# A change to a kernel

A Trainium2 kernel in raw Bass. Each change is traced through the code before it is run; then its result is given, and at the end why.

## The inputs

From the reference program:

~~~python
D_MODEL = 1024
BATCH = 1
SEQ = 256
DEPTH = 2
N_GROUPS = 4
MIX_HEADS = 4
HEAD_DIM = D_MODEL // (N_GROUPS * MIX_HEADS)
GROUP_WIDTH = MIX_HEADS * HEAD_DIM
MIX_WIDTH = N_GROUPS * GROUP_WIDTH
Q_BLOCK = 128
MLSTM_CHUNK = 64
MLSTM_CONV = 4
NSA_CMP_BLOCK = 32
NSA_CMP_STRIDE = 16
NSA_SEL_BLOCK = 64
NSA_N_SEL = 16
NSA_WINDOW = 512
NUM_BUCKETS = 32
MAX_DISTANCE = 128
D_FF = 2816
N_EXPERTS = 8
TOP_K = 2
D_FF_EXPERT = 3584
MOE_ROW_BLOCK = 128
NORM_EPS = 1e-6
MASK_VALUE = 1e30
N_DENSE = (DEPTH + 1) // 2
N_MOE = DEPTH // 2
IN_WIDTHS = (2 * GROUP_WIDTH, GROUP_WIDTH, GROUP_WIDTH, 2 * MIX_HEADS,
             GROUP_WIDTH, GROUP_WIDTH, GROUP_WIDTH, MIX_HEADS,
             GROUP_WIDTH, GROUP_WIDTH, GROUP_WIDTH,
             GROUP_WIDTH, 6 * HEAD_DIM, 3 * MIX_HEADS)
IN_WIDTH = sum(IN_WIDTHS)
kernel_name = "hybrid_parallel_heads_mlstm_fox_sb_nsa_moe"
~~~

The reference program's inputs, by name, type and shape:

~~~text
x: float32 [1, 256, 1024]
c: float32 [1, 1024]
rel_bias: float32 [32, 4]
ada_w: float32 [2, 1024, 6144]
ada_b: float32 [2, 6144]
norm1_g: float32 [2, 1024]
norm2_g: float32 [2, 1024]
w_in: float32 [2, 1024, 3224]
w_out: float32 [2, 1024, 1024]
mlstm_conv_w: float32 [2, 4, 512]
mlstm_gate_b: float32 [2, 8]
mlstm_out_g: float32 [2, 256]
fox_f_b: float32 [2, 4]
fox_q_g: float32 [2, 64]
fox_k_g: float32 [2, 64]
nsa_q_g: float32 [2, 64]
nsa_k_g: float32 [2, 3, 64]
nsa_cmp_pos: float32 [2, 32, 64]
nsa_cmp_wk: float32 [2, 2048, 64]
nsa_cmp_wv: float32 [2, 2048, 64]
nsa_gate_b: float32 [2, 12]
ffn_wg: float32 [1, 1024, 2816]
ffn_wu: float32 [1, 1024, 2816]
ffn_wd: float32 [1, 2816, 1024]
moe_router_w: float32 [1, 1024, 8]
moe_router_b: float32 [1, 8]
moe_wg: float32 [1, 8, 1024, 3584]
moe_wu: float32 [1, 8, 1024, 3584]
moe_wd: float32 [1, 8, 3584, 1024]
~~~

## The kernel

This version passes the check below. Parts that the changes do not touch are left out, as marked.

~~~python
from contextlib import ExitStack
import concourse.bass as bass
from concourse import mybir
F32 = mybir.dt.float32
U32 = mybir.dt.uint32
ALU = mybir.AluOpType
ACT = mybir.ActivationFunctionType
AX = mybir.AxisListType
D = 1024
KC = D // 128
TT = 2
S = 256
# ... lines 13 to 50 left out
NTH = {cg: n for n, cg in enumerate(GROUPS)}
# ... lines 52 to 190 left out
            act("mix_cols", 2)
            pe("wout", 1, 0, (0, 1))
        elif s == 19:
            pe("wout", 0, 1, (0, 1, 2))
        elif s == 20:
            pe("wout", 1, 1, (0, 1))
        elif s == 21:
            pe("wout", 0, 0, (2,))
            dve("finish", 4)
            pe("wout", 1, 0, (2,))
            pe("mix_T", 3)
            dve("mix_cols", 3)
            pe("wout", 1, 1, (2,))
        if l == 0:
            for n in range(SUMS[s], SUMS[s + 1]):
                c, k = divmod(n, KC // 2)
                if c and k == 2:
                    modulated(4 + c)
                dve("ada_sum", 5 + c, 2 * k)
            if SUMS[s] < 5 * KC // 2 == SUMS[s + 1]:
                last_sum = s
            if s == last_sum + 1:
                modulated(9)
    for half, tt in ((0, 0), (1, 0), (0, 1), (1, 1)):
        if l == 1 and (half, tt) == (1, 1):
            pe("raw_T", 0)
        pe("wout", half, tt, (3,))
    return o
ORDER = [mixer_order(l) for l in range(DEPTH)]
ADA, WOUT = [("ada", c) for c in range(12)], [("wout", 0), ("wout", 1)]
WINS = [("win", c) for c in (5, 6, 0, 1, 2, 3, 4)]
SEQ = [(0,) + k for k in ADA[:4] + WINS[:2] + ADA[4:5] + WINS[2:4] + ADA[5:6] + WINS[4:5] + ADA[6:8] + WINS[5:6]
       + ADA[8:9] + WINS[6:] + ADA[9:10] + WOUT]
ADA_FFN = [(0, 10), (0, 11)] + [(1, c) for c in range(12)]
SEQ += [(0, "ffn", c) for c in range(21)]
SEQ += [(1,) + k for k in WINS + WOUT]
AT = {k: n for n, k in enumerate(SEQ)}
ADA_AFTER = {AT[(0, "ffn", 0)] + 3 * (n // 2) + (5 if n % 2 else 3): n for n in range(len(ADA_FFN))}
PRE = RING - 1
FILLED = [sum(n % PRE == s for n in range(len(SEQ))) if s < PRE else 0 for s in range(RING)]
FREED = FILLED[:PRE] + [1]
assert LOADS % RING == 0
class Step:
    def __init__(self, w, tile, y, loads, rounds, first, last, begin, end):
        self.w, self.tile, self.y, self.loads, self.rounds = w, tile, y, loads, rounds
        self.first, self.last, self.begin, self.end = first, last, begin, end
        self.slots = [n % (PRE if rounds is None else RING) for n in loads]
def dense_steps():
    return [Step(w, tt, 2 * tt, [AT[(0, "ffn", 3 * u + p)] for p in range(3)], None, tt == 0, tt == TT - 1, u == 0, u == 6)
            for u, (_, w) in enumerate(FF_UNITS) for tt in range(TT)]
def expert_steps(rounds):
    return [Step(w, 0, 0, [3 * u + p + SHIFT for p in range(3)], rounds, True, True, u == 0, u == 6)
            for u, (_, w) in enumerate(FE_UNITS)]
TEAMS = (((0, 0, 96), (1, 96, 128)), ((2, 0, 128),), ((3, 0, 96), (4, 96, 128)), ((5, 0, 128),), ((6, 0, 64), (7, 64, 128)))
SLOT_RANK, SLOT_CAP = (2, 7, 0, 3, 6, 1, 4, 5), (96, 32, 128, 96, 32, 128, 64, 64)
SPANS = ((0, 4), (2048, 3))
PIECES = 4
RAW_BANKS = ((0, 1), (2, 5))
TILE_BANKS = {1: ((0, 1), (2, 3)), 2: ((0, 1), (4, 5))}
def nth_group(l, n):
    return (1, 0)[n] if l == 1 and n < 2 else n
class Stage:
    def __init__(self, team, s, at):
        self.team, self.s, self.at = team, s, at
        self.f0, self.units = SPANS[s]
        self.first, self.last = s == 0, s == len(SPANS) - 1
        self.members = range(len(TEAMS[team]))
        width = min(32 if (c1 - c0) % 64 else c1 - c0 for _, c0, c1 in TEAMS[team])
        self.lanes = [(m, a, a + width) for m, (_, c0, c1) in enumerate(TEAMS[team]) for a in range(c0, c1, width)]
        self.last_lane = [max(n for n, lane in enumerate(self.lanes) if lane[0] == m) for m in self.members]
        self.load = {}
STAGES = []
for _teams in ((0, 1), (2, 3), (4,)):
    for _s in range(len(SPANS)):
        for _t in _teams:
            STAGES.append(Stage(_t, _s, sum(st.units for st in STAGES)))
for _j, _st in enumerate(STAGES):
    _st.begin = _j == 0 or STAGES[_j - 1].team != _st.team
    _st.end = _j == len(STAGES) - 1 or STAGES[_j + 1].team != _st.team
    _st.run = sum(b.end for b in STAGES[:_j])
# ... lines 271 to 279 stand in the diff
        for m in st.members:
            st.load[part, piece, m] = len(MOE_LOADS)
            MOE_LOADS.append((st, part, piece, m))
    for j in range(len(STAGES) + 1):
        if j < len(STAGES):
            for part in range(2):
                for piece in range(PIECES):
                    add(STAGES[j], part, piece)
        if j:
            for unit in range(STAGES[j - 1].units):
                add(STAGES[j - 1], 2, unit)
_list_loads()
ROUND0, SHIFT = divmod(len(MOE_LOADS), RING)
class Ordered:
    def __init__(self, eng, own):
        self.eng, self.own, self.n, self.base = eng, own, {}, {}
    def __call__(self, ins, sem=None):
        sem = self.own if sem is None else sem
        key = id(sem)
        self.n[key] = self.n.get(key, 0) + 1
        ins.then_inc(sem, 1)
        self.eng.wait_ge(sem, self.n[key] + self.base.get(key, 0))
    def also(self, sem):
        self.n[id(sem)] = self.n.get(id(sem), 0) + 1
        self.eng.sem_inc(sem, 1)
def program(nc, t, out):
    ctx = ExitStack()
    with ctx:
        def sb(name, shape, dt=F32):
            return ctx.enter_context(nc.sbuf_tensor(name, shape, dt))
        def sem(name):
            return ctx.enter_context(nc.semaphore(name))
        ring = sb("ring", [128, RING, SLOT])
        wide = sb("wide", [128, 512])
        x = sb("x_res", [128, TT, D])
        xn = sb("x_norm", [128, TT, D])
        mix = xn
        hT = sb("h_T", [128, KC, S])
        const = sb("const", [128, CONST_W])
        par = sb("par", [128, DEPTH, PAR_W])
        bias = sb("rel_bias_tiles", [128, H, 384])
        biasc = sb("rel_bias_cmp", [128, TT * H, NCMP])
        table = sb("table", [32, H])
        onehot, future = (hT[0:p, 2 * k:2 * k + 2, :].rearrange("p a n -> p (a n)") for k, p in enumerate((32, H)))
        negm = sb("neg_m_run", [H, S])
        ccol = sb("c_col", [128, KC])
        cond = sb("cond", [128, KC])
        acc = sb("ada_acc", [128, 2, 512])
        modc = sb("mod_cols", [128, 48])
        scaleA = sb("mod_scale", [128, 2, KC])
        gate = sb("gate_rows", [128, 2, D])
        cmp_region = sb("cmp_region", [128, 32 * DH])
        cmpw = cmp_region[:, :].rearrange("p (a j d) -> p a j d", a=2, d=DH)
        nT = cmp_region[:, 0:4 * S].rearrange("p (v n) -> p v n", n=S)
        pcT = cmp_region[:, 6 * S:7 * S].rearrange("p (t n) -> p t n", t=TT)
        small = sb("small", [128, 64])
        ss = sb("sumsq", [128, 40])
        rs = sb("rstd", [128, 40])
        prob = sb("prob", [128, 2, 384])
        probT = sb("prob_T", [128, 2, 384])
        probs = [prob[:, 0, :], prob[:, 1, :]]
        probTs = [probT[:, 0, :], probT[:, 1, :]]
        pf, pTf = (a[:, :, :].rearrange("p a n -> p (a n)") for a in (prob, probT))
        graw, gz = wide[0:48, 0:S], wide[0:8, S:2 * S]
        gl, ig0, nmrow = pTf[0:8, 0:S], pTf[0:H, S:2 * S], pTf[0:H, 2 * S:3 * S]
        ucap = pf[0:H, 2 * S:3 * S]
        reverse = pf[:, 384:512]
        wgate = pf[:, 0:KC * 48].rearrange("p (k n) -> p k n", k=KC)
        cumf = sb("cum_logf", [8, S])
        gcol = sb("gate_cols", [128, TT, 16])
        expnm = sb("exp_neg_m", [128, TT, H])
        ng = sb("nsa_gates", [128, TT, 16])
        qk_region = sb("m_s_region", [128, 4 * (3 + S)])
        qkraw = qk_region[:, :].rearrange("p (a n) -> p a n", a=4)
        sT = qk_region[:, 0:4 * S].rearrange("p (a n) -> p a n", a=4)
        hbuf = qk_region[:, 0:1024].rearrange("p (a n) -> p a n", a=2)
        mqkT = sb("m_qk_T", [128, 4, S])
        mv = sb("m_v", [128, TT, H, DH + 1])
        mo = sb("m_o", [128, TT, 256])
        spare = ring[:, PRE, :]
# ... lines 360 to 508 left out
        moe, over = ({n: sem(f"{p}_{n}") for n in (
            "g", "u", "tanh", "h", "T", "T_evac", "d", "onehot", "turned", "turn_evac", "gathered", "in_act", "in_vec",
            "y_0", "y_1", "scattered", "added") + own} for p, own in (
# ... lines 512 to 556 left out
        def _(sp):
# ... lines 558 to 580 left out
            for n, (l, kind, c) in enumerate(SEQ):
# ... lines 582 to 622 left out
            for n, (st, part, piece, m) in enumerate(MOE_LOADS):
# ... lines 624 to 658 left out
        def _(act):
# ... lines 660 to 712 left out
            def mixer(l):
# ... lines 714 to 773 left out
                def head_exps(i):
# ... lines 775 to 781 left out
                    for tt, (a, b) in enumerate(((0, 128), (128, 384))):
# ... lines 783 to 882 left out
        def _(pe):
# ... lines 884 to 949 left out
            def mixer(l):
# ... lines 951 to 1150 left out
                def mix_transposes(j):
# ... lines 1152 to 1156 left out
                    for q, k in enumerate(PAIRS_OF_K[j]):
# ... lines 1158 to 1244 left out
            def turn_picks(f, qs, count):
                pe.wait_ge(f["onehot"], count)
                for at, q in enumerate(qs):
# ... lines 1248 to 1250 left out
            def gather(f, ks, n, picks=None, turns=None, banks=(2, 7), q=0):
                if picks is not None:
                    pe.wait_ge(f["onehot"], picks)
                if turns is not None:
                    pe.wait_ge(f["turn_evac"], turns)
                per_bank = len(ks) // len(banks)
                for at, k in enumerate(ks):
# ... lines 1258 to 1262 left out
            def scatter(i, half):
                pe.wait_ge(over["y_1" if half else "y_0"], i + 1)
                pe.wait_ge(over["turn_evac"], i + 1)
                if half:
                    pe.wait_ge(over["added"], i * 2 + 1)
# ... lines 1268 to 1273 left out
            mixer(0)
            tile_transposes(1, 0)
            swiglu(ffn, dense_steps(), 0, after=lambda j: ada_reduce(*ADA_FFN[j - 1]) if 1 <= j < 13 else None)
            mixer(1)
            router(0, range(4))
            raw_transposes(1)
            router(0, range(4, KC))
            router(1, range(KC))
            pe.wait_ge(picked_ready, 1)
            for tt in range(TT):
                last = mm(ps[5][:, 0:8], ones_all, picked[:, tt, :], start=tt == 0, stop=tt == TT - 1)
            last.then_inc(counts_done, 1)
            for tt in range(TT):
                c = ps[6][:, 8 * tt:8 * tt + 8]
                mm(c, ones_all, picked[:, 0, :], start=True, stop=False)
                if tt:
                    mm(c, ones_all, picked[:, 1, :], start=False, stop=False)
                last = mm(c, cst("minus_tri"), picked[:, tt, :], start=False, stop=True)
            last.then_inc(rank_done, 1)
            pe.wait_ge(xn_act, 9)
            gather(moe, range(4), BLK, 1, banks=(7,))
            gather(moe, range(4, 8), BLK, banks=(2,))
            gather(moe, range(4), BLK, 2, banks=(0,), q=1)
            gather(moe, range(4, 8), BLK, banks=(1,), q=1)
            def moe_up(j, part, between=None):
                st = STAGES[j]
                if st.first and part == 0:
                    pe.wait_ge(moe["in_act"], st.team + 1)
                    pe.wait_ge(moe["in_vec"], st.team + 1)
                if j and part == 0:
                    pe.wait_ge(moe["h"], st.at)
                for piece in range(PIECES):
                    moe_loaded(pe, st, part, piece)
                    for unit in range(st.units):
                        if part and piece == 0:
                            pe.wait_ge(moe["t"], st.at + unit + 1)
                        b = ps[GU[unit]]
                        for k in range(2 * piece, 2 * piece + 2):
                            for n, (m, c0, c1) in enumerate(st.lanes):
                                slot = moe_slot(st, part, piece, m)
                                last = mm(b[c0:c1, :], xT[st.team % 2][:, k, c0:c1], wide_at(slot, st.units)[:, k % 2, 512 * unit:512 * unit + 512],
                                          start=k == 0, stop=k == KC - 1)
                                if piece < PIECES - 1 and unit == st.units - 1 and k % 2 and n == st.last_lane[m]:
                                    last.then_inc(ring_free[slot], 1)
                        if piece == PIECES - 1:
                            last.then_inc(moe["gu"[part]], 1)
                    if between is not None:
                        between(piece)
            def moe_turn(j, unit):
                st = STAGES[j]
                pe.wait_ge(moe["h"], st.at + unit + 1)
                if st.at + unit:
                    pe.wait_ge(moe["T_evac"], st.at + unit)
                for q in range(4):
                    last = nc.tensor.transpose(ps[6][:, 128 * q:128 * q + 128], hbufs[unit][:, q:512:4], ident)
                last.then_inc(moe["T"], 1)
            def moe_down(j):
                st = STAGES[j]
                if st.begin and st.run:
                    pe.wait_ge(moe["y_taken"], 2 * st.run)
                for unit in range(st.units):
                    moe_loaded(pe, st, 2, unit)
                    pe.wait_ge(moe["T_evac"], st.at + unit + 1)
                    end = st.end and unit == st.units - 1
                    for qs in ((0, 1), (2, 3)) if st is STAGES[-1] and end else ((0, 1, 2, 3),):
                        if qs[0]:
                            for m in st.members:
                                pe.wait_ge(ada_full[m], 16 * (len(ADA_FFN) + 1))
                        for half in range(2):
                            for q in qs:
                                for n, (m, c0, c1) in enumerate(st.lanes):
                                    slot = moe_slot(st, 2, unit, m)
                                    last = mm(ps[half][c0:c1, :], hbTs[unit][:, 128 * q + c0:128 * q + c1],
                                              down_at(slot, 512)[:, q, 512 * half:512 * half + 512],
                                              start=st.begin and unit == 0 and q == 0, stop=end and q == 3)
                                    if half and q == 3 and n == st.last_lane[m]:
                                        last.then_inc(ring_free[slot], 1)
                            if end and half == 0 and qs[-1] == 3:
                                last.then_inc(moe["d"], 1)
            def moe_scatter(team, n, bank=7):
# ... lines 1354 to 1360 stand in the diff
                   start=True, stop=True).then_inc(moe["scattered"], 1)
            def beside(j, at):
                if at == 0 and j in TURNED_IN:
                    teams = TURNED_IN[j]
                    if teams == (4,):
                        pe.wait_ge(moe["in_act"], 5)
                    turn_picks(moe, (0, 1) if len(teams) == 2 else (1,), {0: 3, 2: 5, 4: 6}[teams[0]])
                for team, n in RETURNS.get((j, at), ()):
                    moe_scatter(team, n)
                for team in range(2, len(TEAMS)):
# ... lines 1371 to 1376 stand in the diff
                        if team == 4:
                            pe.wait_ge(moe["turn_evac"], 3)
                        gather(moe, range(4, 8), BLK, banks=(7,), q=int(team == 3))
            for j in range(len(STAGES) + 1):
                def between(piece):
                    if j and piece < STAGES[j - 1].units:
                        moe_turn(j - 1, piece)
                    beside(j, piece)
                if j < len(STAGES):
                    moe_up(j, 0, between)
                    moe_up(j, 1)
                    beside(j, 4)
                else:
                    for unit in range(STAGES[-1].units):
                        moe_turn(j - 1, unit)
                if j:
                    moe_down(j - 1)
                if j < len(STAGES):
                    beside(j, 5)
            for n in range(4):
                moe_scatter(len(TEAMS) - 1, n, (7, 2, 3, 4)[n])
            pe.wait_ge(over_ready, 1)
            n_over = pe.value_load(overi[0:1, OVER:OVER + 1], min_val=0, max_val=OVER)
            with pe.If(n_over > 0):
                with pe.Fori(0, OVER) as i:
                    with pe.If(i < n_over):
                        turn_picks(over, (0,), i + 1)
                        gather(over, range(KC), BLK, i + 1, i + 1)
                        pe.wait_ge(over["in_act"], i + 1)
                        pe.wait_ge(over["in_vec"], i + 1)
                        swiglu(over, expert_steps(i * 3 + ROUND0), i * 7)
                        scatter(i, 0)
                        scatter(i, 1)
        @block.vector
        def _(dve):
            do = Ordered(dve, vec_seq)
            V = nc.vector
            TTop, TS, STT = V.tensor_tensor, V.tensor_scalar, V.scalar_tensor_tensor
            do(V.memset(small[:, 63:64], EPS))
            dve.wait_ge(const_in, 96)
            dve.wait_ge(rel_row, 1)
            do(TTop(relrow[:, :], ps[0][0:H, :], future, ALU.add), rel_ready)
            dve.wait_ge(cond_exp, 1)
            do(TS(cond[:, :], cond[:, :], 1.0, None, ALU.add))
            do(V.reciprocal(cond[:, :], cond[:, :]))
            do(TTop(cond[:, :], cond[:, :], ccol[:, :], ALU.mult))
            def ada_sum(l, c, k0):
                i, lin = AT[(l, "ada", c)], 12 * l + c
                w, a = slot_view(i, 512), acc[:, c % 2, :]
                if k0 == 0:
                    loaded(dve, i)
                    if lin >= 2:
                        dve.wait_ge(acc_reduced, lin - 1)
                for k in range(k0, k0 + 2):
                    if k == 0:
                        do(TS(a, w[:, 0, :], cond[:, 0:1], None, ALU.mult))
                        continue
                    ins = STT(a, w[:, k, :], cond[:, k:k + 1], a, ALU.mult, ALU.add)
                    do(ins, acc_ready if k == KC - 1 else None)
                if k0 == KC - 2:
                    dve.sem_inc(ring_free[slot_of(i)], 1)
            def ada_half_sum(c):
                i, a = AT[(0, "ada", c)], acc[:, c % 2, :]
                w = slot_view(i, 512)
                loaded(dve, i)
                if c >= 2:
                    dve.wait_ge(acc_reduced, c - 1)
                do(TS(a, w[:, 0, :], cond[:, 0:1], None, ALU.mult))
                for k in range(1, KC // 2):
                    do(STT(a, w[:, k, :], cond[:, k:k + 1], a, ALU.mult, ALU.add), acc_ready if k == KC // 2 - 1 else None)
            def ada_take(l, c):
                dve.wait_ge(acc_reduced, 12 * l + c + 1)
                if l == 0 and c < 4:
                    dve.sem_inc(ring_free[slot_of(AT[(l, "ada", c)])], 1)
                b = ada_bank(l, c)
                if c in (4, 5, 10, 11):
                    if c == 4:
                        dve.wait_ge(layer_in, 48 * (l + 1))
                    if c == 10:
                        dve.wait_ge(gate2_in, 16 * (l + 1))
# ... lines 1457 to 1500 left out
            def mixer(l):
# ... lines 1502 to 1584 left out
                def part1(i):
# ... lines 1586 to 1602 left out
                    if kind == "fox":
                        for tt, (c0, c1) in enumerate(((0, 128), (128, 384))):
# ... lines 1605 to 1730 left out
                def mix_columns(j):
# ... lines 1732 to 1734 left out
                    if ks[0] < 2:
                        for q, k in enumerate(ks):
# ... lines 1737 to 1753 left out
                for n, (half, tt) in enumerate(((0, 0), (1, 0), (0, 1), (1, 1))):
# ... lines 1755 to 1760 left out
            def swiglu(f, steps, base, do, between=lambda j: None):
                for j, st in enumerate(steps):
# ... lines 1763 to 1785 left out
            def picks_turned(f, count, do, dst):
                dve.wait_ge(f["turned"], count)
                do(V.tensor_copy(dst, ps[7][:, 0:dst.shape[-1]]), f["turn_evac"])
# ... lines 1789 to 1796 left out
            def run_out(st):
                for half in range(2):
                    c = slice(512 * half, 512 * half + 512)
                    y = ysum[YSUM_OF[st.team]][half]
# ... lines 1801 to 1812 left out
            def add_team(team, n, bank=7):
# ... lines 1814 to 1816 left out
                do(TTop(xs, ps[bank][:, :], xs, ALU.add), moe["added"])
            def add_over(half, column, count):
                dve.wait_ge(over["scattered"], count)
                for tt in range(TT):
                    xs = x[:, tt, 512 * half:512 * half + 512]
                    doe(STT(xs, ps[(2, 7)[tt]][:, :], wts[:, tt, bass.ds(column, 1)], xs, ALU.mult, ALU.add), over["added"] if tt else None)
# ... lines 1823 to 1936 left out
            for j, st in enumerate(STAGES):
# ... lines 1938 to 1944 left out
                for hook in range(3):
                    for team, n in RETURNS.get((j, hook), ()):
# ... lines 1947 to 1949 left out
                for team, n in RETURNS.get((j, 3), ()):
                    add_team(team, n)
                for team, (at, hook) in GATHER_B.items():
                    if (at, hook) == (j, 1):
# ... lines 1954 to 1956 left out
                for team, (at, hook) in GATHER_B.items():
                    if (at, hook) == (j, 4):
                        gathered_in(moe, range(4, KC), BLK, 2 * team + 2, do, into=team % 2, bank=7)
                for hook in (4, 5):
                    for team, n in RETURNS.get((j, hook), ()):
# ... lines 1962 to 1969 left out
            with dve.If(n_over > 0):
                with dve.Fori(0, OVER) as i:
                    with dve.If(i < n_over):
                        e = dve.value_load(overi[0:1, bass.ds(i, 1)], min_val=0, max_val=N_EXP - 1)
                        doe = Ordered(dve, over["vec_seq"])
                        doe.base = {id(over["vec_seq"]): i * per_over, id(over["h"]): i * 7, id(over["onehot"]): i,
                                    id(over["turn_evac"]): i, id(over["in_vec"]): i, id(over["y_0"]): i, id(over["y_1"]): i,
                                    id(over["added"]): i * 2}
# ... lines 1978 to 2070 left out
~~~

## The check

Each version is built for the chip and then run in the instruction-level simulator with its race detector on. The run must end, and the outputs must be finite and agree with the reference within bounds. A version can fail by a data race, a semaphore race, a deadlock, NaN or inf, wrong values, a read of memory that it has not written, or a refusal by the build. The simulator fills memory that was never written with NaN and refuses most reads of bytes that still belong to an earlier tile.

## Change 1, to the kernel above

~~~diff
--- before.py
+++ after.py
@@ -271,9 +271,8 @@
 FIRST = [min(_j for _j, _st in enumerate(STAGES) if _st.team == _t) for _t in range(len(TEAMS))]
 GATHER_A, GATHER_B = {2: (2, 4), 3: (4, 0), 4: (6, 4)}, {2: (3, 1), 3: (4, 4), 4: (7, 1)}
 PICKED_IN, WEIGHED_IN, TURNED_IN = {2: (2, 3), 6: (4,)}, {5: (2, 3), 6: (4,)}, {1: (0, 1), 5: (2, 3), 7: (4,)}
-RETURNS = {(j, hook): [(2 * (j - 8) + n // 4, n % 4) for n in pieces]
-           for j in (8, 9) for hook, pieces in enumerate(((0,), (1,), (2,), (3,), (4, 5), (6, 7)))}
-YSUM_OF = (0, 1, 2, 3, 0)
+RETURNS = {(j, hook + (j == 5)): [(team, hook)] for j, team in ((5, 0), (6, 1), (8, 2), (9, 3)) for hook in range(4)}
+YSUM_OF = (0, 1, 0, 1, 0)
 MOE_LOADS = []
 def _list_loads():
     def add(st, part, piece):
@@ -1354,7 +1353,7 @@
                 half, tt = divmod(n, 2)
                 pe.wait_ge(moe["y_1" if half else "y_0"], team + 1)
                 if n == 0:
-                    pe.wait_ge(moe["turn_evac"], team // 2 + 1)
+                    pe.wait_ge(moe["turn_evac"], (2, 2, 2, 2, 3)[team])
                 if bank == 7 and team + n:
                     pe.wait_ge(moe["added"], 4 * team + n)
                 mm(ps[bank][:, :], pickT[team][:, tt, :], ysum[YSUM_OF[team]][half],
@@ -1371,6 +1370,8 @@
                     if GATHER_A[team] == (j, at):
                         if team != 3:
                             pe.wait_ge(moe["turn_evac"], 1 if team == 2 else 2)
+                        if team == 4:
+                            pe.wait_ge(moe["added"], 8)
                         gather(moe, range(4), BLK, {2: 4, 3: 4, 4: 6}[team], banks=(7,), q=int(team == 3))
                     if GATHER_B[team] == (j, at):
                         pe.wait_ge(moe["in_act"], team + 1)
~~~

### Trace

1. The hunks in order.
   - `RETURNS` moves the scatter and add of teams 0 to 3 from stages 8 and 9 to stages 5, 6, 8 and 9. It touches `ps[7]`, `ysum`, `x`, `scattered` and `added`.
   - `YSUM_OF` goes from (0,1,2,3,0) to (0,1,0,1,0).
   - The `turn_evac` wait in `moe_scatter` becomes (2,2,2,2,3).
   - Gather A of team 4 gains a wait for `added` >= 8.

2. Stage table by hand: j0 t0, j1 t1, j2 t0, j3 t1, j4 t2, j5 t3, j6 t2, j7 t3, j8 t4, j9 t4. PE runs `moe_down(j-1)` in trip j, after `moe_up(j,1)` and `beside(j,4)`. The new keys are (5,1..4) for team 0 pieces 0..3, (6,0..3) for team 1, (8,0..3) for team 2 and (9,0..3) for team 3.

3. Is each `ysum` complete when it is scattered? Team 0's last stage is j2, so its products end in trip 3, and `y_0`/`y_1` >= 1 is awaited in trip 5. Team 1 ends in trip 4 and is read in trip 6 at value 2. Team 2 ends in trip 7 and is read in trip 8 at value 3. Team 3 ends in trip 8 and is read in trip 9 at value 4. Half 1 is first read at n=2, which waits `y_1`. Teams finish in order 0 to 4, so the values fit.

4. Does sharing `ysum` let team 2 overwrite team 0 too early? Team 2's first output comes from `moe_down(4)` in trip 5, issued after `beside(5,4)` has issued team 0's piece 3. `run_out` needs that run's products, of which half 0 is signalled by `moe["d"]` on a later matmul. The Trainium skill's tensor-engine page says matmuls start and complete in program order, so that signal covers the scatters. Team 3 against team 1: last read at (6,3), first write after `moe_down(5)` at the end of trip 6. Team 4 writes after trip 9 begins at the earliest, while team 2 is read in trip 8. The wait lines inside `run_out` are left out; its data dependency on the run is what matters here.

5. Bank 7 in trip 5. `turn_picks` for teams (2,3) writes it at (5,0). The first scatter at (5,1), n=0, waits `turn_evac` >= 2, which follows `picks_turned` copying `ps[7]` out. With the old value 1 this would have been open; the new tuple closes it. Pieces 1 to 3 wait `added` 1, 2, 3.

6. Bank 7 in trips 6 and 7. Team 1 waits `added` 4..7 at hooks 0..3. Gather A of team 4 at (6,4) follows piece 3, whose evacuation makes `added` 8: the new wait. At (7,0) `turn_picks` first waits `in_act` 5, so gather A is out. At (7,1) gather B waits `turn_evac` 3.

7. Bank 7 in trip 8. Team 2's first scatter waits only `added` 8 and `turn_evac` 2, both met long before; is gather B still unread? `moe_up(8,0)` starts with `st.first`, team 4, and waits `in_vec` >= 5 before any `beside(8,0)`. Gather B of team 4 is therefore read. Team 3 follows at `added` 12..15, and team 4's tail at 16 in bank 7.

8. Can Vector and PE block each other? Vector adds hooks 0..2, then 3, then handles gather B, then hooks 4 and 5. Trips with gather B, (3,1), (4,4), (7,1), have no returns now. In trip 5 the add for (5,1) needs the scatter, which needs `picks_turned`. Its Vector position is left out, yet in trip 7 gather B needs the same order, and the Vector code for hook 1 gathers comes after hook 3 adds. A placement before the adds is natural, in 1938 to 1944. It is not visible, so some risk stays. At (6,4) the wait for `added` 8 needs only adds from hooks 0..3, which Vector reaches first.

9. Does anything else read `x` or `pickT` early? Gathers take normalized rows; `pickT` of teams 0 to 3 coexisted until trip 9 before, so distinct storage is implied. The order of `scattered` remains team-major, 0..19, so add counts still correspond. No operand changes its kind or engine.

10. The riskiest new access is team 2's `run_out` into `ysum[0]`, closed by PE order ahead of `moe_down(4)`. Bank 7 is closed by the tuple and the `added` 8 wait. The remaining doubt is the hidden Vector order in trip 5. The forecast is a pass.

Verdict before the run: it passes the check (chance of passing: 83 in 100).

### Result

The version passed the check. It also gave the right result on a Trainium2 chip.

## Why change 1 passed

A near version failed with a data race:

~~~text
PsumBankConflict: PSUM bank conflict (core 0): PE WRITE(bank7) and the earlier DVE READ(bank7) both use PSUM bank 7, partitions 0-31, and nothing orders them: the earlier instruction is DVE instruction #837 and engine PE is only synchronized with DVE instructions through #836.
Prior Instruction I-9697 : DVE TensorCopy wait:S[moe_turned]>=2 out=[dt.float32@rel_bias_tiles_set+1024:[[1536, 128], [1, 512]]] in=[dt.float32@bank7_set:[[512, 128], [1, 512]]]  update:S[moe_turn_evac]++1
[cut]
~~~

From that version to this one:

~~~diff
--- before.py
+++ after.py
@@ -1354,5 +1354,5 @@
                 pe.wait_ge(moe["y_1" if half else "y_0"], team + 1)
                 if n == 0:
-                    pe.wait_ge(moe["turn_evac"], team // 2 + 1)
+                    pe.wait_ge(moe["turn_evac"], (2, 2, 2, 2, 3)[team])
                 if bank == 7 and team + n:
                     pe.wait_ge(moe["added"], 4 * team + n)
~~~

The weak place is bank 7 in trip 5. `turn_picks` for teams (2, 3) writes it at hook 0, and Vector copies it out in `picks_turned`, which raises `moe["turn_evac"]` to 2. The moved `RETURNS` then puts team 0's first scatter into the same bank at hook 1. For that scatter `team + n` is 0, so the `added` wait is skipped; of the printed waits, only the `turn_evac` one can cover that copy.

The near version computes `team // 2 + 1`, which is 1 for team 0. The first evacuation already met that value. Its message shows the result: the prior instruction is the TensorCopy that waits for `moe_turned` >= 2 and reads bank 7, and PE is synchronized only through Vector instruction #836, one short of #837. The message does not name the PE write's source line; team 0's scatter at (5, 1) is the likely one.

The tuple `(2, 2, 2, 2, 3)[team]` asks for 2, so the copy is finished before the write. Only teams 0 and 1 get a new value, and team 1 is also held by `added`. The rule comes from the message: two engines' uses of one PSUM bank and quadrant must be ordered. The Trainium skill's PSUM page agrees and calls two engines' accesses to one bank and quadrant at the same time a hardware error. The passing version was also right on the chip; the near version on a chip is not run.

The trace in hindsight. The forecast was right. Step 5 decided it: it named the `turn_evac` >= 2 wait and said that the old value 1 would leave the bank open, which is what the near run shows.

Step 9 is false where it says "coexisted until trip 9 before": the old `RETURNS` scattered teams 0 and 1 in trip 8 and teams 2 and 3 in trip 9, so all four were needed together only into trip 8. Step 7 is also false where it says that team 2's first scatter "waits only" `added` 8 and `turn_evac` 2: `moe_scatter` first waits for `y_0` >= 3, which step 3 had counted.

Recounted and right: the stage table, the `added` values 4 to 7, 8, 12 to 15 and 16, and the 20 scatters in team order.

Step 8 rested on a guess about the left-out Vector placement of `picks_turned`, and step 4 on the left-out `run_out` waits. The pass settles both: neither a deadlock nor a race over the shared `ysum` buffers appeared.

To carry over. When a PSUM write is moved to an earlier trip, recount its semaphore thresholds against the bank's latest reader in that trip, above all for the first use, where a conditional wait such as `if bank == 7 and team + n` is skipped.
